# A change to a kernel

A Trainium2 kernel in raw Bass. Each change is traced through the code before it is run; then its result is given, and at the end why.

## The inputs

From the reference program:

~~~python
D_MODEL = 1024
BATCH = 1
SEQ = 512
DEPTH = 1
HEAD_DIM = 64
SC_WIDTH = D_MODEL
SC_HEADS = SC_WIDTH // HEAD_DIM
SC_WIN = 3
SSM_WIDTH = D_MODEL
SSM_HEADS = SSM_WIDTH // HEAD_DIM
SSM_GROUPS = 2
SSM_STATE = 128
SSM_CONV = 4
SSM_CHUNK = 128
SSM_GN = SSM_GROUPS * SSM_STATE
SSM_CONV_DIM = SSM_WIDTH + 2 * SSM_GN
MIX_WIDTH = SC_WIDTH + SSM_WIDTH
IN_WIDTH = 3 * SC_WIDTH + SSM_WIDTH + SSM_CONV_DIM + SSM_HEADS
IN_SPLITS = [SC_WIDTH, 2 * SC_WIDTH, 3 * SC_WIDTH, 3 * SC_WIDTH + SSM_WIDTH,
             3 * SC_WIDTH + SSM_WIDTH + SSM_CONV_DIM]
PEER_HEADS = 8
PEER_NKEYS = 128
PEER_EXPERTS = PEER_NKEYS * PEER_NKEYS
PEER_TOPK = 16
PEER_DKEY = 256
PEER_HALF = PEER_DKEY // 2
PEER_BLOCK = 128
DEEPNORM_ALPHA = (2.0 * DEPTH) ** 0.25
DEEPNORM_BETA = (8.0 * DEPTH) ** -0.25
LN_EPS = 1e-5
RMS_EPS = 1e-6
kernel_name = "hymba_conv_ssd_peer_deepnorm_adaln"
_drawn_inputs = setup_inputs
def setup_inputs(seed: int = 0) -> dict:
    key = jax.random.key(seed)
    ks = jax.random.split(key, 24)
    f32 = jnp.float32
    nrm = lambda k, shp, s: jax.random.normal(k, shp, f32) * s
    dt0 = jnp.exp(jax.random.uniform(ks[9], (DEPTH, SSM_HEADS), f32, math.log(1e-3), math.log(1e-1)))
    return {
        "x": nrm(ks[0], (BATCH, SEQ, D_MODEL), 1.0),
        "c": nrm(ks[1], (BATCH, D_MODEL), 1.0),
        "w_cond": nrm(ks[2], (DEPTH, D_MODEL, 6 * D_MODEL), 0.2 * D_MODEL ** -0.5),
        "b_cond": nrm(ks[3], (DEPTH, 6 * D_MODEL), 0.02),
        "w_in": nrm(ks[4], (DEPTH, D_MODEL, IN_WIDTH), D_MODEL ** -0.5),
        "sc_conv_w": nrm(ks[5], (DEPTH, SC_WIN, SC_WIDTH), SC_WIN ** -0.5),
        "ssm_conv_w": nrm(ks[6], (DEPTH, SSM_CONV, SSM_CONV_DIM), SSM_CONV ** -0.5),
        "ssm_conv_b": nrm(ks[7], (DEPTH, SSM_CONV_DIM), 0.02),
        "dt_bias": dt0 + jnp.log(-jnp.expm1(-dt0)),
        "a_log": jnp.log(jax.random.uniform(ks[10], (DEPTH, SSM_HEADS), f32, 1.0, 16.0)),
        "d_skip": 1.0 + nrm(ks[11], (DEPTH, SSM_HEADS), 0.02),
        "sc_norm_w": 1.0 + nrm(ks[12], (DEPTH, SC_WIDTH), 0.02),
        "ssm_norm_w": 1.0 + nrm(ks[13], (DEPTH, SSM_WIDTH), 0.02),
        "w_out": nrm(ks[14], (DEPTH, MIX_WIDTH, D_MODEL), DEEPNORM_BETA * MIX_WIDTH ** -0.5),
        "ln1_g": 1.0 + nrm(ks[15], (DEPTH, D_MODEL), 0.02),
        "ln1_b": nrm(ks[16], (DEPTH, D_MODEL), 0.02),
        "w_query": nrm(ks[17], (DEPTH, D_MODEL, PEER_HEADS * PEER_DKEY), D_MODEL ** -0.5),
        "sub_keys1": nrm(ks[18], (DEPTH, PEER_HEADS, PEER_NKEYS, PEER_HALF), PEER_HALF ** -0.5),
        "sub_keys2": nrm(ks[19], (DEPTH, PEER_HEADS, PEER_NKEYS, PEER_HALF), PEER_HALF ** -0.5),
        "expert_u": nrm(ks[20], (DEPTH, PEER_EXPERTS, D_MODEL), D_MODEL ** -0.5),
        "expert_v": nrm(ks[21], (DEPTH, PEER_EXPERTS, D_MODEL), DEEPNORM_BETA),
        "ln2_g": 1.0 + nrm(ks[22], (DEPTH, D_MODEL), 0.02),
        "ln2_b": nrm(ks[23], (DEPTH, D_MODEL), 0.02),
    }
def setup_inputs(seed=0):
    import zlib
    import numpy as np
    out = dict(_drawn_inputs(seed))
    spreads = {}
    factors = {'d_skip': 2.868, 'ln2_g': 2.82, 'ln2_b': 2.909}
    for name, (base, spread) in spreads.items():
        noise = np.random.default_rng([zlib.crc32(name.encode()), seed]).standard_normal(out[name].shape)
        drawn = base * np.exp(spread * noise) if base else spread * noise
        out[name] = __import__('jax').numpy.asarray(drawn.astype(out[name].dtype))
    for name, factor in factors.items():
        out[name] = (out[name] * factor).astype(out[name].dtype)
    return out
~~~

## The kernel

This version passes the check below. Parts that the changes do not touch are left out, as marked.

~~~python
from contextlib import ExitStack
import concourse.bass as bass
from concourse import mybir
F32 = mybir.dt.float32
F32R = mybir.dt.float32r
U32 = mybir.dt.uint32
ALU = mybir.AluOpType
ACT = mybir.ActivationFunctionType
AX_X = mybir.AxisListType.X
P = 128
T, D = 512, 1024
TT, KD = T // P, D // P
HD = 64
SH = 16
NG = 2
HPG = SH // NG
GW = HPG * HD
KX = 12
NSC = 8
K_SC, K_SSM = 3, 4
HEADS, TOPK, NKEYS = 8, 16, 128
PICKS = HEADS * TOPK
# ... lines 23 to 28 stand in the diff
            return ctx.enter_context(nc.sbuf_tensor(name, shape, dt))
        def sem(name):
            return ctx.enter_context(nc.semaphore(name))
# ... lines 32 to 42 stand in the diff
        x_c = sb("x_chunk", [P, D])
        xdt = sb("x_dt", [P, D])
# ... lines 45 to 50 stand in the diff
        conv = sb("conv_out", [P, 2, T])
        csb = sb("sc_c_copy", [P, T])
        ysq = sb("sc_square", [P, T])
        rs = sb("sc_rstd", [P, T])
        tri = sb("causal", [P, P])
        ones = sb("ones", [P, P])
        grp = sb("head_mean", [P, P])
        cact = sb("c_act", [P, 2, KD])
# ... lines 59 to 70 left out
        adt = sb("a_dt", [P, TT, SH])
        cums = sb("cums", [P, 3, TT, SH])
        ecums = sb("exp_cums", [P, 3, TT, SH])
        ssum = sb("y_square_sum", [P, 2, NG])
        with nc.sbuf_tensor("decay", [P, SH, P], F32) as decay:
            pass
# ... lines 77 to 84 stand in the diff
            "xbc_act", "dt_mm", "dt_x", "dt_exp", "dt_w", "dt_ln", "adt", "z_out", "cum_mm", "cums", "ecums",
            "c_copied", "h_used", "ysc", "ysq", "mean_mm", "mean_out", "rstd", "ysc_norm", "xtr_mm", "x_copied",
            "xdt", "xde", "xskip", "row_mm", "seg", "dexp", "cb_mm", "btm", "cbm", "weights", "st_mm", "st_out",
            "yd_mm", "yo_mm", "yo_out", "y_gated", "ysum", "yln", "yrstd", "yn", "ytr_mm", "yT", "gate_mm", "gate",
            "yhi", "ylo", "tile_mm", "out", "chain")}
        XBC0, Z0, SC0 = 0, KX, KX + NG * 4
# ... lines 91 to 96 stand in the diff
            if n < SC0:
                return a["w_z"][n - Z0]
            if n < OUT0:
                return a["w_sc"][n - SC0]
# ... lines 101 to 109 stand in the diff
            return ap[:, c, g * HPG:(g + 1) * HPG].unsqueeze(2).to_broadcast([P, HPG, HD])
        def heads(ap):
            return ap.rearrange("p (h d) -> p h d", d=HD)
        with nc.Block() as block:
            @block.sync
# ... lines 115 to 133 stand in the diff
                    if n == SC0:
                        sp.wait_ge(s["u1lo"], KD)
                        sp.dma_start(x_tm[:, :, :], a["x"].rearrange("b (c p) d -> p (b c) d", p=P))\
                            .then_inc(s["x_in"], 16)
            @block.gpsimd
            def _(pool):
                pool.memset(ident[:, :], 0.0).then_inc(s["consts"], 1)
                pool.memset(tri[:, :], 1.0).then_inc(s["consts"], 1)
                pool.memset(ones[:, :], 1.0).then_inc(s["consts"], 1)
# ... lines 143 to 154 left out
                    .then_inc(s["wdt_lo"], 1)
                def split_lo(n):
# ... lines 157 to 163 stand in the diff
                    pool.wait_ge(s["xdt"], NG * c + NG)
                    if c:
                        pool.wait_ge(s["st_mm"], NG * c)
                    for g in range(NG):
                        pool.tensor_tensor(heads(xde[:, g * GW:(g + 1) * GW]), heads(xdt[:, g * GW:(g + 1) * GW]),
                                           per_head(ecums[:, 2], c, g), ALU.mult).then_inc(s["xde"], 1)
                def skip(c):
                    for g in range(NG):
                        pool.tensor_tensor(heads(x_c[:, g * GW:(g + 1) * GW]), heads(x_c[:, g * GW:(g + 1) * GW]),
                                           rows[:, 2, g * HPG:(g + 1) * HPG].unsqueeze(2).to_broadcast([P, HPG, HD]),
                                           ALU.mult).then_inc(s["xskip"], 1)
# ... lines 175 to 190 left out
            def _(act):
# ... lines 192 to 201 left out
                act.activation(cact[:, 1, :], cact[:, 0, :], ACT.Silu).then_inc(s["cact"], 1)
                act.wait_ge(s["wdt_in"], 16)
                act.activation(wdthi[:, :, :], wdt[:, :, :], ACT.Copy).then_inc(s["wdt_hi"], 1)
                act.wait_ge(s["par_in"], 16 * 9)
# ... lines 206 to 215 stand in the diff
                    act.wait_ge(s["u1"], k + 1)
                    act.activation(u1hi[:, k, :], xT[:, k, :], ACT.Copy).then_inc(s["u1hi"], 1)
# ... lines 218 to 222 left out
                for m in range(KX):
                    split_hi(XBC0 + m + 1) if m else None
                    act.wait_ge(s["unit"], XBC0 + m + 1)
                    if m >= 2:
                        act.wait_ge(s["conv_done"], m - 1)
                    act.activation(pad[:, m % 2, K_SSM - 1:], bank[m % 4][:, :], ACT.Copy).then_inc(s["xbc_copied"], 1)
# ... lines 229 to 232 left out
                for n in range(Z0, SC0):
                    if n > Z0:
                        split_hi(n + 1)
                    if (n - Z0) % 4 == 3:
                        half = (n - Z0) // 4
                        act.wait_ge(s["unit"], n + 1)
                        if n == SC0 - 1:
                            split_hi(SC0 + 1)
                        for c in range(TT):
                            act.activation(zs[:, c, half * 512:(half + 1) * 512], bank[c][:, :], ACT.Silu)\
                                .then_inc(s["z_out"], 1)
# ... lines 244 to 249 left out
                def sc_rstd(j):
                    act.wait_ge(s["mean_mm"], j + 1)
                    if j:
                        act.wait_ge(s["ysc_norm"], j)
                    act.activation(rs[:, :], bank[5][:, :], ACT.Ln, bias=eps_rms).then_inc(s["mean_out"], 1)
                    act.wait_ge(s["mean_out"], j + 1)
                    act.activation(rs[:, :], rs[:, :], ACT.Exp, scale=-0.5).then_inc(s["rstd"], 1)
                def chunk_copies(c):
                    for g in range(NG):
# ... lines 259 to 262 left out
                        act.activation(x_c[:, g * 512:(g + 1) * 512], bank[3 + g][:, :], ACT.Copy)\
                            .then_inc(s["x_copied"], 1)
# ... lines 265 to 267 left out
                    act.activation(btm[:, :], bank[5][:, 0:NG * P], ACT.Copy).then_inc(s["btm"], 1)
                def decays(c):
                    for q in range(4):
                        act.wait_ge(s["seg"], 4 * c + q + 1)
                        act.activation(decay[:, 4 * q:4 * q + 4, :], decay[:, 4 * q:4 * q + 4, :], ACT.Exp)\
                            .then_inc(s["dexp"], 1)
                def chunk_rstd(c):
                    act.wait_ge(s["y_gated"], c + 1)
                    for g in range(NG):
                        act.activation(x_c[:, g * GW:(g + 1) * GW], y[:, g * GW:(g + 1) * GW], ACT.Square,
                                       accum_out=ssum[:, 0, g:g + 1]).then_inc(s["ysum"], 1)
                    act.wait_ge(s["ysum"], NG * c + NG)
                    if c:
                        act.wait_ge(s["yn"], c)
                    act.activation(ssum[:, 1, :], ssum[:, 0, :], ACT.Ln, scale=1.0 / GW, bias=eps_rms)\
                        .then_inc(s["yln"], 1)
                    act.wait_ge(s["yln"], c + 1)
# ... lines 285 to 303 stand in the diff
                    act.activation(ysq[:, :], ymixT[:, j, :], ACT.Square).then_inc(s["ysq"], 1)
                    if j == 0:
                        act.wait_ge(s["cums"], 2)
# ... lines 307 to 314 stand in the diff
                        .then_inc(s["gate"], 1)
                def split_y(k):
                    if k >= NSC:
                        act.wait_ge(s["yT"], NG * TT)
                    act.wait_ge(s["ysc_norm"], min(k + 1, NSC))
                    if k >= 2:
# ... lines 321 to 326 stand in the diff
                    split_y(k)
            @block.vector
            def _(dve):
                links = [0]
                def link(ins):
                    links[0] += 1
                    ins.then_inc(s["chain"], 1)
                    dve.wait_ge(s["chain"], links[0])
                link(dve.memset(eps_tile[:, 0:1], RMS_EPS))
                link(dve.memset(eps_tile[:, 1:2], LN_EPS))
# ... lines 337 to 349 stand in the diff
                    ins.then_inc(s["cond_sum"], 1)
                for i in range(CA):
                    sum_cond(i)
                dve.wait_ge(s["par_in"], 16 * 9)
                dve.wait_ge(s["cond_mm"], CA)
                dve.tensor_tensor(cond[:, 0:CA], bank[5][:, 0:CA], bcond[:, 0:CA], ALU.add).then_inc(s["cond_out"], 1)
# ... lines 356 to 362 left out
                for k in range(KD):
                    dve.tensor_scalar(xT[:, k, :], xT[:, k, :], cond[:, 8 + k:9 + k], cond[:, k:k + 1],
                                      ALU.mult, ALU.add).then_inc(s["u1"], 1)
# ... lines 366 to 385 left out
                dve.tensor_scalar(dtb[:, 5], dtb[:, 0], -1.0, None, ALU.mult).then_inc(s["dt_x"], 1)
# ... lines 387 to 391 left out
                dve.wait_ge(s["cond_mm"], CA + CB)
                dve.tensor_tensor(cond[:, CA:48], bank[5][:, CA:48], bcond[:, CA:48], ALU.add).then_inc(s["cond_out"], 1)
# ... lines 394 to 409 left out
                dve.tensor_scalar(adt[:, :, :], dtb[:, 5], -1.0, None, ALU.mult).then_inc(s["adt"], 1)
# ... lines 411 to 414 left out
                dve.tensor_tensor(cums[:, 2], cums[:, 1], cums[:, 0], ALU.subtract).then_inc(s["cums"], 1)
                def sc_conv(j):
# ... lines 417 to 423 stand in the diff
                    for k in range(K_SC):
                        src = pad[:, j % 2, K_SSM - K_SC + k:K_SSM - K_SC + k + T]
                        if k == 0:
                            link(dve.tensor_scalar(o, src, scw[:, j, 0:1], None, ALU.mult))
                        else:
                            link(dve.scalar_tensor_tensor(out=o, in0=src, scalar=scw[:, j, k:k + 1], in1=o,
# ... lines 430 to 450 stand in the diff
                        for r in range(4):
                            h = 4 * q + r
                            ins = dve.tensor_scalar(decay[:, h, :], bank[6 + q % 2][:, r * P:(r + 1) * P],
                                                    cums[:, 0, c, h:h + 1], 0.0, ALU.subtract, ALU.min)
                        ins.then_inc(s["seg"], 1)
# ... lines 456 to 477 left out
                def part2(c):
                    if c < TT - 1:
                        state_update(c, 0)
                    if c:
                        dve.wait_ge(s["ytr_mm"], NG * c)
                        for g in range(NG):
                            dve.wait_ge(s["yo_mm"], NG * (c - 1) + g + 1)
                            dve.tensor_tensor(heads(y[:, g * GW:(g + 1) * GW]), heads(bank[6 + g][:, :]),
                                              per_head(ecums[:, 0], c, g), ALU.mult).then_inc(s["yo_out"], 1)
                        dve.wait_ge(s["yo_out"], NG * c)
                        for g in range(NG):
                            dve.wait_ge(s["yd_mm"], NG * c + g + 1)
                            yg = y[:, g * GW:(g + 1) * GW]
                            link(dve.tensor_tensor(yg, yg, bank[3 + g][:, :], ALU.add))
                    else:
                        for g in range(NG):
                            dve.wait_ge(s["yd_mm"], g + 1)
                            link(dve.tensor_copy(y[:, g * GW:(g + 1) * GW], bank[3 + g][:, :]))
                    dve.wait_ge(s["xskip"], NG * c + NG)
                    link(dve.tensor_tensor(y[:, :], y[:, :], x_c[:, :], ALU.add))
                    dve.tensor_tensor(y[:, :], y[:, :], zs[:, c, :], ALU.mult).then_inc(s["y_gated"], 1)
                    if c < TT - 1:
                        state_update(c, 1)
                def chunk_norm(c):
                    dve.wait_ge(s["yrstd"], c + 1)
                    link(dve.tensor_scalar(y[:, 0:GW], y[:, 0:GW], ssum[:, 1, 0:1], None, ALU.mult))
                    dve.tensor_scalar(y[:, GW:D], y[:, GW:D], ssum[:, 1, 1:2], None, ALU.mult).then_inc(s["yn"], 1)
                def part3(c):
                    for g in range(NG):
                        dve.wait_ge(s["ytr_mm"], NG * c + g + 1)
                        dve.tensor_tensor(ymixT[:, 8 + 4 * g:12 + 4 * g, cs(c)],
                                          bank[3 + g][:, :].rearrange("p (j t) -> p j t", t=P),
# ... lines 510 to 538 stand in the diff
                    dve.wait_ge(s["tile_mm"], c + 1)
                    for h in range(2):
                        hs = slice(h * 512, (h + 1) * 512)
                        link(dve.tensor_tensor(y[:, hs], bank[2 * c + h][:, :], state[:, hs], ALU.mult))
# ... lines 543 to 545 left out
                    dve.wait_ge(s["out"], c + 1)
            @block.tensor
# ... lines 548 to 555 stand in the diff
                    for k in range(KD):
                        ks = slice(k * P, (k + 1) * P)
                        if each_k:
                            each_k(k)
                        pe.matmul(bank[b][:, :], whi[:, n % 2, ks], u1hi[:, k, :], start=(k == 0), stop=False)
                        pe.matmul(bank[b][:, :], whi[:, n % 2, ks], u1lo[:, k, :], start=False, stop=False)
# ... lines 562 to 567 stand in the diff
                    if m >= 4:
                        pe.wait_ge(s["xbc_copied"], m - 3)
# ... lines 570 to 577 stand in the diff
                        for left, right in ((u1hi, wdthi), (u1hi, wdtlo), (u1lo, wdthi)):
                            ins = pe.matmul(bank[4][:, c * SH:(c + 1) * SH], left[:, k, cs(c)], right[:, k, :],
                                            start=(k == 0 and right is wdthi and left is u1hi),
                                            stop=(k == KD - 1 and left is u1lo))
                ins.then_inc(s["dt_mm"], 1)
                for n in range(Z0, SC0):
                    q = (n - Z0) % 4
                    pe.wait_ge(s["lo"], n + 1)
                    for c in range(TT):
                        if q == 0:
                            if n == Z0:
                                pe.wait_ge(s["xbc_copied"], KX - 3 + c)
                            else:
                                pe.wait_ge(s["z_out"], c + 1)
                        for k in range(2):
                            kk = 2 * q + k
                            for left, right in ((u1hi, whi), (u1hi, wlo), (u1lo, whi)):
                                ins = pe.matmul(bank[c][:, :], left[:, kk, cs(c)],
                                                right[:, n % 2, k * 512:(k + 1) * 512],
# ... lines 597 to 603 stand in the diff
                    if j % 2 == 0:
                        pe.wait_ge(s["btm"], j // 2 + 1)
                        pe.wait_ge(s["cbm"], j // 2 + 1)
# ... lines 607 to 621 stand in the diff
                        for j in range(4):
                            ins = pe.transpose(bank[3 + g][:, j * P:(j + 1) * P], xbcT[:, 4 * g + j, cs(c)], ident[:, :])
                        ins.then_inc(s["xtr_mm"], 1)
                    pe.wait_ge(s["mean_out"], 2 * c) if c else pe.wait_ge(s["cond_out"], 2)
                    for g in range(NG):
                        pe.transpose(bank[5][:, g * P:(g + 1) * P], xbcT[:, 8 + g, cs(c)], ident[:, :])
                    for g in range(NG):
# ... lines 629 to 646 stand in the diff
                def part2(c):
                    pe.wait_ge(s["mean_out"], 2 * c + 1)
                    if c < TT - 1:
                        pe.wait_ge(s["xde"], NG * c + NG)
                        chunk_state(c, 0)
                    pe.wait_ge(s["xdt"], NG * c + NG)
                    if c:
                        pe.wait_ge(s["seg"], 4 * c + 4)
                        for g in range(NG):
                            pe.wait_ge(s["st_out"], NG * (c - 1) + g + 1)
                            pe.matmul(bank[6 + g][:, :], xbcT[:, 10 + g, cs(c)], state[:, g * GW:(g + 1) * GW],
                                      start=True, stop=True).then_inc(s["yo_mm"], 1)
                    for g in range(NG):
                        pe.wait_ge(s["weights"], NG * c + g + 1)
                        for r in range(HPG):
                            h = g * HPG + r
                            ins = pe.matmul(bank[3 + g][:, r * HD:(r + 1) * HD], decay[:, h, :],
                                            xdt[:, h * HD:(h + 1) * HD], start=True, stop=True)
                        ins.then_inc(s["yd_mm"], 1)
                    if c < TT - 1:
                        pe.wait_ge(s["st_out"], NG * c + 1)
                        chunk_state(c, 1)
                def part3(c):
                    pe.wait_ge(s["yn"], c + 1)
                    for g in range(NG):
                        for j in range(4):
# ... lines 673 to 697 stand in the diff
                    ins = pe.matmul(bank[6 + m // 4][:, (m % 4) * P:(m % 4 + 1) * P],
# ... lines 699 to 718 stand in the diff
                        ins.then_inc(s["unit"], 1)
def wait(eng, sem, value):
    if not (isinstance(value, int) and value <= 0):
        eng.wait_ge(sem, value)
# ... lines 723 to 727 left out
def router(nc, a, x_tm, cond, ident, eps_tile, h_dram, g_dram):
    with ExitStack() as ctx:
        def sb(name, shape, dt=F32):
            return ctx.enter_context(nc.sbuf_tensor(name, shape, dt))
        def sem(name):
            return ctx.enter_context(nc.semaphore(name))
        bank = [ctx.enter_context(nc.psum_tensor(f"rt_bank{i}", [P, 512], F32)) for i in range(8)]
# ... lines 735 to 738 left out
        raw = sb("u_raw", [P, 4, KD * P])
        whi = sb("u_hi", [P, 2, KD * P], F32R)
        wlo = sb("u_lo", [P, 2, KD * P], F32R)
# ... lines 742 to 764 left out
        loaded = [sem(f"r_loaded{i}") for i in range(4)]
        h_saved = [sem(f"h_saved{i}") for i in range(2)]
        g_saved = [sem(f"g_saved{i}") for i in range(2)]
        s = {n: sem("r_" + n) for n in (
# ... lines 769 to 783 left out
        with nc.Block() as block:
            @block.sync
            def _(sp):
                for r, name in enumerate(("ln1_g", "ln1_b")):
                    sp.dma_start(lnr[:, r, :], a[name][0, :].partition_broadcast(P)).then_inc(s["rows_in"], 16)
                sp.dma_start(keys[:, :, :], a["keysT"]).then_inc(s["keys_in"], 16)
                def load(n, u, g):
                    slot = (n if isinstance(n, int) else u) % 4
                    wait(sp, s["lo"], n - 3)
                    sp.dma_start(raw[:, slot, :], chunk_dram(n).rearrange("p k e -> p (k e)"))\
                        .then_inc(loaded[slot], 16)
# ... lines 795 to 797 left out
            def _(pool):
                pool.iota(iota[:, :], [[1, NKEYS]], base=0, channel_multiplier=0,
                          allow_small_or_imprecise_dtypes=True).then_inc(s["iota"], 1)
                def split_lo(n, u, g):
                    slot = (n if isinstance(n, int) else u) % 4
                    pool.wait_ge(s["hi"], n + 1)
                    wait(pool, s["h_mm"], n - 1)
                    pool.tensor_tensor(wlo[:, slot % 2, :], raw[:, slot, :], whi[:, slot % 2, :].bitcast(F32),
                                       ALU.subtract).then_inc(s["lo"], 1)
# ... lines 807 to 809 left out
            def _(act):
# ... lines 811 to 816 left out
                for k in range(KD):
# ... lines 818 to 822 left out
                    act.activation(u2hi[:, k, :], u2f[:, k % 2, :], ACT.Copy).then_inc(s["hi_u2"], 1)
                def split_hi(n, u, g):
                    slot = (n if isinstance(n, int) else u) % 4
                    act.wait_ge(loaded[slot], (n // 4) * 16 + 16 if isinstance(n, int) else (n + (4 - slot)) * 4)
                    wait(act, s["h_mm"], n - 1)
                    act.activation(whi[:, slot % 2, :], raw[:, slot, :], ACT.Copy).then_inc(s["hi"], 1)
                def query_out(n):
                    act.wait_ge(s["h_mm"], n + 1)
                    if n == 0:
                        act.wait_ge(s["lo_u2"], KD)
                    act.activation(qT[:, n, :], bank[n % 2][:, :], ACT.Copy).then_inc(s["h_act"], 1)
# ... lines 834 to 878 left out
            def _(dve):
                links = [0]
                def link(ins, base=0):
                    links[0] += 1
                    ins.then_inc(s["chain"], 1)
                    dve.wait_ge(s["chain"], base + links[0])
# ... lines 885 to 925 left out
                with dve.Fori(0, TT) as c:
# ... lines 927 to 952 left out
                    dve.tensor_tensor(
                        pk[:, 2, bass.ds(c, 1), :].rearrange("p c (h k) -> p (c h) k", k=TOPK), tv[:, :, :],
                        tv[:, :, 0:1].to_broadcast([P, HEADS, TOPK]), ALU.subtract).then_inc(s["shifted"], 1)
# ... lines 956 to 987 left out
            def _(pe):
# ... lines 989 to 994 left out
                pe.wait_ge(s["lo_u2"], KD)
                pe.wait_ge(s["u2f"], KD)
# ... lines 997 to 1036 left out
def experts(nc, a, x_tm, cond, ident, eps_tile, h_dram, g_dram, out):
    with ExitStack() as ctx:
        def sb(name, shape, dt=F32):
            return ctx.enter_context(nc.sbuf_tensor(name, shape, dt))
        def sem(name):
            return ctx.enter_context(nc.semaphore(name))
        bank = [ctx.enter_context(nc.psum_tensor(f"ex_bank{i}", [P, 512], F32)) for i in range(8)]
# ... lines 1044 to 1070 left out
        with nc.Block() as block:
# ... lines 1072 to 1119 left out
            def _(dve):
# ... lines 1121 to 1135 left out
                def link(ins):
                    links[0] += 1
                    ins.then_inc(s["chain"], 1)
                    dve.wait_ge(s["chain"], links[0])
# ... lines 1140 to 1187 left out
        def sb(name, shape):
            return ctx.enter_context(nc.sbuf_tensor(name, shape, F32))
# ... lines 1190 to 1232 left out
~~~

## The check

Each version is built for the chip and then run in the instruction-level simulator with its race detector on. The run must end, and the outputs must be finite and agree with the reference within bounds. A version can fail by a data race, a semaphore race, a deadlock, NaN or inf, wrong values, a read of memory that it has not written, or a refusal by the build. The simulator fills memory that was never written with NaN and refuses most reads of bytes that still belong to an earlier tile.

## Change 1, to the kernel above

~~~diff
--- before.py
+++ after.py
@@ -23,6 +23,8 @@
 LN_EPS, RMS_EPS = 1e-5, 1e-6
 ALPHA = 2.0 ** 0.25
 FLOOR = -3.0e38
+RAW = 4
+CSLOTS = 8
 def mixer(nc, a, x_tm, cond, ident, eps_tile):
     with ExitStack() as ctx:
         def sb(name, shape, dt=F32):
@@ -32,11 +34,9 @@
         bank = [ctx.enter_context(nc.psum_tensor(f"mix_bank{i}", [P, 512], F32)) for i in range(8)]
         u1hi = sb("u1_hi", [P, KD, T], F32R)
         u1lo = sb("u1_lo", [P, KD, T], F32R)
-        raw = sb("w_raw", [P, 3, D])
+        raw = sb("w_raw", [P, RAW, D])
         whi = sb("w_hi", [P, 2, D], F32R)
         wlo = sb("w_lo", [P, 2, D], F32R)
-        craw = sb("w_cond_raw", [P, 2, D])
-        csum = sb("cond_sum", [P, 2, P])
         xbcT = sb("xbcT", [P, KX, T])
         ymixT = sb("ymixT", [P, 16, T])
         zs = sb("z_silu", [P, TT, D])
@@ -45,6 +45,8 @@
         xde = sb("x_dt_end", [P, D])
         state = sb("ssm_state", [P, D])
         y = sb("y_chunk", [P, D])
+        craw = ymixT[:, 0:2 * CSLOTS, :].rearrange("p (s h) t -> p s (h t)", h=2)
+        csum = state[:, :].rearrange("p (s n) -> p s n", n=P)
         btm = sb("b_tokens", [P, NG * P])
         cbm = sb("cb_masked", [P, NG, P])
         pad = sb("conv_in", [P, 2, T + K_SSM - 1])
@@ -77,8 +79,8 @@
         yhi = sb("ymix_hi", [P, 2, T], F32R)
         ylo = sb("ymix_lo", [P, 2, T], F32R)
         xT = x_tm[:, :, :].rearrange("p c d -> p (c d)").rearrange("p (k t) -> p k t", t=T)
-        loaded = [sem(f"w_loaded{i}") for i in range(3)]
-        c_loaded = [sem(f"cond_loaded{i}") for i in range(2)]
+        loaded = [sem(f"w_loaded{i}") for i in range(RAW)]
+        c_loaded = [sem(f"cond_loaded{i}") for i in range(CSLOTS)]
         s = {n: sem("m_" + n) for n in (
             "xT_in", "x_in", "wdt_in", "c_in", "par_in", "consts", "pads_zero", "cact", "cond_sum", "cond_mm",
             "cond_out", "u1", "u1hi", "u1lo", "hi", "lo", "unit", "wdt_hi", "wdt_lo", "xbc_copied", "conv_done",
@@ -91,6 +93,7 @@
         OUT0 = SC0 + 3 * NSC
         UNITS = OUT0 + 16
         CA, CB = 16, 32
+        CX = CB // 2
         def unit_dram(n):
             if n < Z0:
                 return a["w_xbc"][n]
@@ -101,9 +104,13 @@
             return a["w_out"][n - OUT0]
         def cond_units_at(n):
             if n < KX:
-                return range(CA + n, CA + n + 1)
-            first = CA + KX + (n - KX) * 20 // 8
-            return range(first, CA + KX + (n - KX + 1) * 20 // 8)
+                return range(CA + CX * n // KX, CA + CX * (n + 1) // KX)
+            rest = CB - CX
+            return range(CA + CX + rest * (n - KX) // (SC0 - KX), CA + CX + rest * (n - KX + 1) // (SC0 - KX))
+        def on_pe(i):
+            return i < CA and i % 3 == 1
+        def sums(i):
+            return sum(not on_pe(u) for u in range(i + 1))
         def cs(c):
             return slice(c * P, (c + 1) * P)
         def per_head(ap, c, g):
@@ -115,19 +122,19 @@
             def _(sp):
                 sp.dma_start(cact[:, 0, :], a["cT"]).then_inc(s["c_in"], 16)
                 def load_cond(i):
-                    if i >= 2:
-                        sp.wait_ge(s["cond_sum"], i - 1)
-                    sp.dma_start(craw[:, i % 2, :], a["w_cond"][i].rearrange("p k n -> p (k n)"))\
-                        .then_inc(c_loaded[i % 2], 16)
+                    if i >= CSLOTS:
+                        sp.wait_ge(s["cond_mm"], i - CSLOTS + 1)
+                    sp.dma_start(craw[:, i % CSLOTS, :], a["w_cond"][i].rearrange("p k n -> p (k n)"))\
+                        .then_inc(c_loaded[i % CSLOTS], 16)
                 for i in range(CA):
                     load_cond(i)
-                    if i == 0:
+                    if i == CSLOTS - 1:
                         sp.dma_start(xT, a["xT"]).then_inc(s["xT_in"], 16)
                 for n in range(UNITS):
-                    if n >= 3:
-                        sp.wait_ge(s["lo"], n - 2)
-                    sp.dma_start(raw[:, n % 3, :], unit_dram(n).rearrange("p k n -> p (k n)"))\
-                        .then_inc(loaded[n % 3], 16)
+                    if n >= RAW:
+                        sp.wait_ge(s["lo"], n - RAW + 1)
+                    sp.dma_start(raw[:, n % RAW, :], unit_dram(n).rearrange("p k n -> p (k n)"))\
+                        .then_inc(loaded[n % RAW], 16)
                     if n < SC0:
                         for i in cond_units_at(n):
                             load_cond(i)
@@ -157,7 +164,7 @@
                     pool.wait_ge(s["hi"], n + 1)
                     if n >= 2:
                         pool.wait_ge(s["unit"], n - 1)
-                    pool.tensor_tensor(wlo[:, n % 2, :], raw[:, n % 3, :], whi[:, n % 2, :].bitcast(F32),
+                    pool.tensor_tensor(wlo[:, n % 2, :], raw[:, n % RAW, :], whi[:, n % 2, :].bitcast(F32),
                                        ALU.subtract).then_inc(s["lo"], 1)
                 def leaving(c):
                     pool.wait_ge(s["ecums"], 1)
@@ -206,10 +213,10 @@
                 def split_hi(n):
                     if n >= UNITS:
                         return
-                    act.wait_ge(loaded[n % 3], 16 * (n // 3 + 1))
+                    act.wait_ge(loaded[n % RAW], 16 * (n // RAW + 1))
                     if n >= 2:
                         act.wait_ge(s["unit"], n - 1)
-                    act.activation(whi[:, n % 2, :], raw[:, n % 3, :], ACT.Copy).then_inc(s["hi"], 1)
+                    act.activation(whi[:, n % 2, :], raw[:, n % RAW, :], ACT.Copy).then_inc(s["hi"], 1)
                 split_hi(0)
                 split_hi(1)
                 for k in range(KD):
@@ -285,19 +292,21 @@
                     act.activation(ssum[:, 1, :], ssum[:, 1, :], ACT.Exp, scale=-0.5).then_inc(s["yrstd"], 1)
                 for j in range(NSC):
                     n = SC0 + 3 * j
-                    if j:
-                        sc_rstd(j - 1)
+                    if j % 2:
+                        decays(j // 2)
+                    elif j:
+                        chunk_rstd(j // 2 - 1)
                     split_hi(n + 2)
                     act.wait_ge(s["unit"], n + 1)
                     if j:
                         act.wait_ge(s["h_used"], j)
-                    act.activation(csb[:, :], bank[1][:, :], ACT.Copy).then_inc(s["c_copied"], 1)
+                    act.activation(csb[:, :], bank[0][:, :], ACT.Copy).then_inc(s["c_copied"], 1)
+                    if j:
+                        sc_rstd(j - 1)
                     split_hi(n + 3)
-                    if j % 2:
-                        decays(j // 2)
-                    elif j:
-                        chunk_rstd(j // 2 - 1)
                     split_hi(n + 4)
+                    if j == NSC - 1:
+                        chunk_rstd(TT - 1)
                     act.wait_ge(s["ysc"], j + 1)
                     if j:
                         act.wait_ge(s["mean_mm"], j)
@@ -307,8 +316,6 @@
                         act.activation(ecums[:, :, :, :], cums[:, :, :, :], ACT.Exp).then_inc(s["ecums"], 1)
                     if j % 2 == 0:
                         chunk_copies(j // 2)
-                sc_rstd(NSC - 1)
-                chunk_rstd(TT - 1)
                 for h in range(2):
                     act.wait_ge(s["gate_mm"], h + 1)
                     act.activation(state[:, h * 512:(h + 1) * 512], bank[6 + h][:, :], ACT.Copy)\
@@ -321,6 +328,7 @@
                         act.wait_ge(s["unit"], OUT0 + k - 1)
                     act.activation(yhi[:, k % 2, :], ymixT[:, k, :], ACT.Copy).then_inc(s["yhi"], 1)
                 split_y(0)
+                sc_rstd(NSC - 1)
                 split_y(1)
                 for k in range(2, 16):
                     split_hi(OUT0 + k)
@@ -337,13 +345,15 @@
                 dve.memset(pad[:, :, 0:K_SSM - 1], 0.0).then_inc(s["pads_zero"], 1)
                 dve.wait_ge(s["cact"], 1)
                 def sum_cond(i):
-                    dve.wait_ge(c_loaded[i % 2], 16 * (i // 2 + 1))
-                    if i >= 2:
-                        dve.wait_ge(s["cond_mm"], i - 1)
-                    o = csum[:, i % 2, :]
-                    link(dve.tensor_scalar(o, craw[:, i % 2, 0:P], cact[:, 1, 0:1], None, ALU.mult))
+                    if on_pe(i):
+                        return
+                    dve.wait_ge(c_loaded[i % CSLOTS], 16 * (i // CSLOTS + 1))
+                    if i >= CSLOTS:
+                        dve.wait_ge(s["cond_mm"], i - CSLOTS + 1)
+                    o = csum[:, i % CSLOTS, :]
+                    link(dve.tensor_scalar(o, craw[:, i % CSLOTS, 0:P], cact[:, 1, 0:1], None, ALU.mult))
                     for k in range(1, KD):
-                        ins = dve.scalar_tensor_tensor(out=o, in0=craw[:, i % 2, k * P:(k + 1) * P],
+                        ins = dve.scalar_tensor_tensor(out=o, in0=craw[:, i % CSLOTS, k * P:(k + 1) * P],
                                                        scalar=cact[:, 1, k:k + 1], in1=o, op0=ALU.mult, op1=ALU.add)
                         if k < KD - 1:
                             link(ins)
@@ -417,7 +427,7 @@
                     n = SC0 + 3 * j
                     dve.wait_ge(s["unit"], n + 2)
                     dve.wait_ge(s["c_copied"], j + 1)
-                    dve.tensor_tensor(pad[:, j % 2, K_SSM - 1:], bank[2][:, :], csb[:, :], ALU.mult)\
+                    dve.tensor_tensor(pad[:, j % 2, K_SSM - 1:], bank[1][:, :], csb[:, :], ALU.mult)\
                         .then_inc(s["h_used"], 1)
                     dve.wait_ge(s["h_used"], j + 1)
                     o = conv[:, j % 2, :]
@@ -430,21 +440,22 @@
                                                           op0=ALU.mult, op1=ALU.add))
                 def sc_out(j):
                     dve.wait_ge(s["unit"], SC0 + 3 * j + 3)
-                    dve.tensor_tensor(ymixT[:, j, :], bank[0][:, :], conv[:, j % 2, :], ALU.mult)\
+                    dve.tensor_tensor(ymixT[:, j, :], bank[2][:, :], conv[:, j % 2, :], ALU.mult)\
                         .then_inc(s["ysc"], 1)
                 def sc_norm(j):
                     dve.wait_ge(s["rstd"], j + 1)
                     dve.scalar_tensor_tensor(out=ymixT[:, j, :], in0=ymixT[:, j, :], scalar=scn[:, j:j + 1],
                                              in1=rs[:, :], op0=ALU.mult, op1=ALU.mult).then_inc(s["ysc_norm"], 1)
                 def part1(c):
-                    for g in range(NG):
-                        dve.wait_ge(s["x_copied"], NG * c + g + 1)
-                        if c:
-                            dve.wait_ge(s["yd_mm"], NG * c)
-                            dve.wait_ge(s["xde"], NG * c)
-                        dve.tensor_tensor(heads(xdt[:, g * GW:(g + 1) * GW]), heads(x_c[:, g * GW:(g + 1) * GW]),
-                                          per_head(dt, c, g), ALU.mult).then_inc(s["xdt"], 1)
                     for q in range(4):
+                        if q == 2:
+                            for g in range(NG):
+                                dve.wait_ge(s["x_copied"], NG * c + g + 1)
+                                if c:
+                                    dve.wait_ge(s["xde"], NG * c)
+                                dve.tensor_tensor(heads(xdt[:, g * GW:(g + 1) * GW]),
+                                                  heads(x_c[:, g * GW:(g + 1) * GW]),
+                                                  per_head(dt, c, g), ALU.mult).then_inc(s["xdt"], 1)
                         dve.wait_ge(s["row_mm"], 4 * c + q + 1)
                         if c:
                             dve.wait_ge(s["yd_mm"], NG * c)
@@ -510,29 +521,31 @@
                                           ssn[:, 4 * g:4 * g + 4].unsqueeze(2).to_broadcast([P, 4, P]), ALU.mult)\
                             .then_inc(s["yT"], 1)
                 for j in range(NSC):
-                    if j:
-                        sc_norm(j - 1)
-                    sc_conv(j)
                     if j % 2:
                         chunk_weights(j // 2)
                     elif j:
                         chunk_norm(j // 2 - 1)
+                        part3(j // 2 - 1)
+                    sc_conv(j)
+                    if j:
+                        sc_norm(j - 1)
+                    if j % 2:
+                        part2(j // 2)
                     sc_out(j)
                     if j % 2 == 0:
-                        if j:
-                            part3(j // 2 - 1)
                         part1(j // 2)
-                    else:
-                        part2(j // 2)
-                sc_norm(NSC - 1)
-                chunk_norm(TT - 1)
-                part3(TT - 1)
-                for k in range(16):
+                def split_y(k):
                     dve.wait_ge(s["yhi"], k + 1)
                     if k >= 2:
                         dve.wait_ge(s["unit"], OUT0 + k - 1)
                     dve.tensor_tensor(ylo[:, k % 2, :], ymixT[:, k, :], yhi[:, k % 2, :].bitcast(F32), ALU.subtract)\
                         .then_inc(s["ylo"], 1)
+                chunk_norm(TT - 1)
+                split_y(0)
+                part3(TT - 1)
+                sc_norm(NSC - 1)
+                for k in range(1, 16):
+                    split_y(k)
                 dve.wait_ge(s["x_in"], 16)
                 dve.wait_ge(s["gate"], 2)
                 for c in range(TT):
@@ -548,8 +561,15 @@
             def _(pe):
                 pe.wait_ge(s["consts"], 8)
                 def cond_column(i):
-                    pe.wait_ge(s["cond_sum"], i + 1)
-                    pe.matmul(bank[5][:, i:i + 1], csum[:, i % 2, :], ones[:, 0:1], start=True, stop=True)\
+                    if on_pe(i):
+                        pe.wait_ge(c_loaded[i % CSLOTS], 16 * (i // CSLOTS + 1))
+                        for k in range(KD):
+                            ins = pe.matmul(bank[5][:, i:i + 1], craw[:, i % CSLOTS, k * P:(k + 1) * P],
+                                            cact[:, 1, k:k + 1], start=(k == 0), stop=(k == KD - 1))
+                        ins.then_inc(s["cond_mm"], 1)
+                        return
+                    pe.wait_ge(s["cond_sum"], sums(i))
+                    pe.matmul(bank[5][:, i:i + 1], csum[:, i % CSLOTS, :], ones[:, 0:1], start=True, stop=True)\
                         .then_inc(s["cond_mm"], 1)
                 def channel_unit(n, b, each_k=None):
                     pe.wait_ge(s["lo"], n + 1)
@@ -562,6 +582,7 @@
                         ins = pe.matmul(bank[b][:, :], wlo[:, n % 2, ks], u1hi[:, k, :], start=False,
                                         stop=(k == KD - 1))
                     ins.then_inc(s["unit"], 1)
+                pe.wait_ge(s["cact"], 1)
                 for i in range(CA):
                     cond_column(i)
                 for m in range(KX):
@@ -570,8 +591,9 @@
                     channel_unit(XBC0 + m, m % 4, (lambda k: pe.wait_ge(s["u1lo"], k + 1)) if m == 0 else None)
                     if m == 0:
                         pe.wait_ge(s["cond_out"], 1)
-                    for i in cond_units_at(XBC0 + m):
-                        cond_column(i)
+                    else:
+                        for i in cond_units_at(XBC0 + m - 1):
+                            cond_column(i)
                 pe.wait_ge(s["wdt_lo"], 1)
                 for c in range(TT):
                     for k in range(KD):
@@ -597,7 +619,7 @@
                                                 start=(kk == 0 and left is u1hi and right is whi),
                                                 stop=(kk == KD - 1 and left is u1lo))
                     ins.then_inc(s["unit"], 1)
-                    for i in cond_units_at(n):
+                    for i in cond_units_at(n - 1):
                         cond_column(i)
                 def sc_mean(j):
                     pe.wait_ge(s["ysq"], j + 1)
@@ -607,15 +629,27 @@
                     elif j < NSC - 1:
                         pe.wait_ge(s["st_out"], NG * (j // 2) + NG)
                     pe.matmul(bank[5][:, :], grp[:, :], ysq[:, :], start=True, stop=True).then_inc(s["mean_mm"], 1)
-                def sc_products(j):
-                    n = SC0 + 3 * j
-                    for r, (b, free) in enumerate(((1, "c_copied"), (2, "h_used"), (0, "ysc"))):
-                        if j:
-                            pe.wait_ge(s[free], j)
-                        else:
-                            pe.wait_ge(s["z_out"], TT + b + 1)
-                        channel_unit(n + r, b)
+                def sc_unit(j, r, free):
+                    if j:
+                        pe.wait_ge(s[free], j)
+                    else:
+                        pe.wait_ge(s["z_out"], TT + r + 1)
+                    channel_unit(SC0 + 3 * j + r, r)
+                def row_sums(c, q):
+                    if q >= 2:
+                        pe.wait_ge(s["seg"], 4 * c + q - 1)
+                    elif c >= 2:
+                        pe.wait_ge(s["yo_out"], NG * (c - 1))
+                    elif c == 1:
+                        pe.wait_ge(s["seg"], 4)
+                    for r in range(4):
+                        ins = pe.matmul(bank[6 + q % 2][:, r * P:(r + 1) * P],
+                                        adt[:, c, 4 * q + r:4 * q + r + 1].to_broadcast([P, P]), tri[:, :],
+                                        start=True, stop=True)
+                    ins.then_inc(s["row_mm"], 1)
                 def part1(c):
+                    row_sums(c, 0)
+                    row_sums(c, 1)
                     for g in range(NG):
                         if c:
                             pe.wait_ge(s["yT"], NG * (c - 1) + g + 1)
@@ -629,18 +663,8 @@
                         ins = pe.matmul(bank[5][:, 256 + g * P:256 + (g + 1) * P], xbcT[:, 8 + g, cs(c)],
                                         xbcT[:, 10 + g, cs(c)], start=True, stop=True)
                     ins.then_inc(s["cb_mm"], 1)
-                    for q in range(4):
-                        if q >= 2:
-                            pe.wait_ge(s["seg"], 4 * c + q - 1)
-                        elif c >= 2:
-                            pe.wait_ge(s["yo_out"], NG * (c - 1))
-                        elif c == 1:
-                            pe.wait_ge(s["seg"], 4)
-                        for r in range(4):
-                            ins = pe.matmul(bank[6 + q % 2][:, r * P:(r + 1) * P],
-                                            adt[:, c, 4 * q + r:4 * q + r + 1].to_broadcast([P, P]), tri[:, :],
-                                            start=True, stop=True)
-                        ins.then_inc(s["row_mm"], 1)
+                    row_sums(c, 2)
+                    row_sums(c, 3)
                 def chunk_state(c, g):
                     pe.matmul(bank[5][:, :], btm[:, g * P:(g + 1) * P], xde[:, g * GW:(g + 1) * GW],
                               start=True, stop=True).then_inc(s["st_mm"], 1)
@@ -673,25 +697,37 @@
                             k = 4 * g + j
                             ins = pe.transpose(bank[3 + g][:, j * P:(j + 1) * P], y[:, k * P:(k + 1) * P], ident[:, :])
                         ins.then_inc(s["ytr_mm"], 1)
+                def out_unit(k, c):
+                    w = (OUT0 + k) % 2
+                    for left, right in ((yhi, whi), (yhi, wlo), (ylo, whi)):
+                        for h in range(2):
+                            ins = pe.matmul(bank[2 * c + h][:, :], left[:, k % 2, cs(c)],
+                                            right[:, w, h * 512:(h + 1) * 512],
+                                            start=(k == 0 and left is yhi and right is whi),
+                                            stop=(k == 15 and left is ylo))
+                    return ins
+                for i in cond_units_at(SC0 - 1):
+                    cond_column(i)
                 for j in range(NSC):
+                    sc_unit(j, 0, "c_copied")
                     if j:
                         sc_mean(j - 1)
-                    sc_products(j)
                     if j == 0:
                         pe.wait_ge(s["adt"], 1)
                         for r, m in enumerate((tri, ones)):
                             pe.matmul(bank[7][:, r * TT * SH:(r + 1) * TT * SH], m[:, :],
                                       adt[:, :, :].rearrange("p c h -> p (c h)"), start=True, stop=True)\
                                 .then_inc(s["cum_mm"], 1)
+                    elif j % 2 == 0:
+                        part3(j // 2 - 1)
+                    sc_unit(j, 1, "h_used")
+                    if j == 0:
                         pe.wait_ge(s["cums"], 1)
+                    if j % 2:
+                        part2(j // 2)
+                    sc_unit(j, 2, "ysc")
                     if j % 2 == 0:
-                        if j:
-                            part3(j // 2 - 1)
                         part1(j // 2)
-                    else:
-                        part2(j // 2)
-                sc_mean(NSC - 1)
-                part3(TT - 1)
                 pe.wait_ge(s["cond_out"], 5)
                 pe.wait_ge(s["yo_out"], NG * (TT - 1))
                 for m in range(KD):
@@ -699,20 +735,22 @@
                                     cond[:, 16 + m:17 + m].to_broadcast([P, P]), ident[:, :], start=True, stop=True)
                     if m % 4 == 3:
                         ins.then_inc(s["gate_mm"], 1)
+                sc_mean(NSC - 1)
+                pe.wait_ge(s["lo"], OUT0 + 1)
+                pe.wait_ge(s["ylo"], 1)
+                out_unit(0, 0)
+                part3(TT - 1)
                 pe.wait_ge(s["gate"], 2)
+                out_unit(0, 3)
+                pe.wait_ge(s["yT"], NG * TT)
+                out_unit(0, 1)
                 pe.wait_ge(s["mean_out"], NSC)
-                pe.wait_ge(s["yT"], NG * TT)
-                for k in range(16):
+                out_unit(0, 2).then_inc(s["unit"], 1)
+                for k in range(1, 16):
                     pe.wait_ge(s["lo"], OUT0 + k + 1)
                     pe.wait_ge(s["ylo"], k + 1)
-                    w = (OUT0 + k) % 2
                     for c in range(TT):
-                        for left, right in ((yhi, whi), (yhi, wlo), (ylo, whi)):
-                            for h in range(2):
-                                ins = pe.matmul(bank[2 * c + h][:, :], left[:, k % 2, cs(c)],
-                                                right[:, w, h * 512:(h + 1) * 512],
-                                                start=(k == 0 and left is yhi and right is whi),
-                                                stop=(k == 15 and left is ylo))
+                        ins = out_unit(k, c)
                         if k == 15:
                             ins.then_inc(s["tile_mm"], 1)
                     if k < 15:
~~~

### Trace

**Step 1. Inventory.**
- Constants `RAW = 4`, `CSLOTS = 8`; `raw` goes from 3 to 4 slots.
- `craw` becomes a view of `ymixT`, `csum` a view of `state`; `loaded` has 4 semaphores, `c_loaded` 8.
- `CX`, new `cond_units_at`, `on_pe`, `sums`.
- SP: cond loads wait `cond_mm`; xT is issued at i=7; raw loads use `% RAW`. Pool and ACT splits also use `% RAW`.
- ACT: csb from bank 0; decays/chunk_rstd, sc_rstd and the tail move.
- DVE: `sum_cond` skips PE units; banks 1 and 2 for h and gate; xdt moves between q=1 and q=2; loop and tail reorder.
- PE: direct cond columns, columns one unit late, `sc_unit`, `row_sums`, `out_unit`, reordered loop and tail.

**Step 2. Shapes and space.** `ymixT[:, 0:16]` is 16×512 fp32. Pairing h=2 merges strides 512 and 1 into a contiguous 1024, so 8 slots fit exactly. `state` holds 8×128 = 1024. Removed: 8 KiB + 1 KiB. Added: 4 KiB of raw. SBUF shrinks by 5 KiB. Seven more semaphores is small against the 256 on the core, of which some are reserved, that the Trainium skill gives in its overview page.

**Step 3. Cond slots.** Load i=8 waits `cond_mm >= 1`, so column 0 is done. PE column 0 waited `cond_sum >= 1`, so DVE has read slot 0. Load 9 waits 2; column 1 is on PE and its last matmul increments `cond_mm`, so the PE reads of slot 1 are over. Last load, 47, waits 40, which covers column 39 in slot 7. DVE for i=9 waits `c_loaded[1] >= 32`; load 9 is issued only after PE saw 16, so two DMAs never share the semaphore in flight.

Can `cond_sum` be miscounted where DVE skips? PE units are 1, 4, 7, 10, 13. `sums(2)` = 2 (units 0, 2); `sums(8)` = 6 (0, 2, 3, 5, 6, 8); `sums(15)` = 11. DVE increments once for each of these. Closed.

csum slot i%8 is rewritten after `cond_mm >= i-7`, so its reader is done. Column i on PE computes sum over k of craw_k.T @ cact_k, the same sum. Operands are fp32 SBUF, output is one PSUM column, start at k=0; clearing bank 5's bits leaves older columns' data intact, as the Trainium skill's PSUM page says. `pe.wait_ge(s["cact"], 1)` covers cact.

**Step 4. Are all columns issued, and can SP block?** `cond_units_at(0)` = {16}, (6) = {24}, (11) = {30, 31}, (12) = {32, 33}, (19) = {46, 47}. PE takes 0..10 after units 1..11, 11..18 after 12..19, and 19 before the j loop: all 32. SP at n=6 blocks for column 16, issued after unit 1. At n=12 it blocks for column 25 (group 7, after unit 8). At n=19, for column 39 (group 15, after unit 16). None needs a weight not yet loaded. The DVE calls for these units are in left-out lines.

Bank 5: column 16 now comes after unit 1, after `cond_out >= 1` was waited at m=0. DVE reads 16..47 before part1(0)'s bank 5 write, which waits `cond_out >= 2`.

**Step 5. Aliases against later owners.** The first ymixT write is sc_out(0), waiting unit SC0+3, issued by PE after every column; DVE itself waited `cond_mm >= 48`. The same wait covers `state`. No craw DMA remains, since each was waited on by its consumer.

**Step 6. Raw ring.** Load n=4 waits `lo >= 1`; lo(0) follows hi(0), so both readers of slot 0 are done. ACT waits `loaded[0] >= 32` for n=4. Consistent.

**Step 7. SC banks.** r=0,1,2 use banks 0,1,2. For j=0 the waits are `z_out >= 5, 6, 7`, matching c=0,1,2 of the second half. Who frees bank 3 for the transposes of part1(0)? Unit 22 needs `lo >= 23`, hence split_hi(22), which follows the eighth z_out activation on ACT's strict FIFO queue; beyond that, csb's c_copied and DVE's ysc also stand behind it. For j≥1 c_copied, h_used, ysc release 0, 1, 2, and their readers now name exactly those banks.

**Step 8. First trip.** PE unit 20, then waits adt. Could adt need unit 21? DVE has it before the j loop; its ACT inputs are outside the fully printed ACT j loop, so before it. Then cum_mm in bank 7, unit 21, `cums >= 1`, unit 22, row_sums(0,0) and (0,1) in banks 6 and 7: bank 7 was read. DVE q=0 and q=1 need row_mm 1 and 2, then x_copied from the transposes that PE issues next. row_sums(0,2) waits seg 1. No cycle.

**Step 9. Removed wait in part1.** `yd_mm >= NG*c` stood before the xdt write. The q=0 trip performs the same wait before q=2 writes xdt. xde's wait stays. Closed by position.

**Step 10. Trips 1 and 2.** j=1, n=23: ACT decays(0), split 25, csb. PE unit 23, sc_mean(0) after btm and cbm, unit 24, part2(0), unit 25. DVE weights, conv (unit 25 count), norm(0) via rstd, part2(0), out. ACT's split_hi(27) waits unit 26, which follows part2; part2 needs DVE past sc_norm(0), whose rstd ACT issues before that split. No cycle.

j=2: ACT chunk_rstd(0) waits y_gated 1, from DVE j=1. DVE chunk_norm(0), then part3(0) waits ytr_mm. PE reaches part3(0) after unit 26 and sc_mean(1), needing ysq 2 and st_out 2, both from j=1. Then part1(1): row_sums(1,0) waits seg 4; for c=2 yo_out 2 frees banks 6/7. Bank 5 waits mean_out 2, which ACT gives after its csb copy.

**Step 11. Trip 7.** n=41: splits 43, 44, 45, then chunk_rstd(3), before ysc 8. PE part2(3) waits mean_out 7, given by sc_rstd(6) before these splits; unit 43 already has its split. DVE part2(3) gives y_gated 4. Runs through.

**Step 12. Tail.** PE gates banks 6/7 after yo_out 6, sc_mean(7) (bank 5 free by mean_out 7). ACT gate, split_y(0) with ysc_norm 1, then sc_rstd(7). DVE chunk_norm(3), split_y(0), part3(3). PE out_unit(0,0) in banks 0/1: ylo 1 stands behind c_copied and h_used. Transposes use 3/4; out_unit(0,3) waits gate 2; (0,1) in 2/3 waits yT 8; (0,2) in 4/5 waits mean_out 8 and increments unit to 45. Splits 46 and yhi slot 0 at k=2 both wait 45. Every bank starts once; k=15 increments tile_mm per c.

Pool's interleave of split_lo, leaving and skip is left out. xdt now depends only on row sums and transposes that PE issues before unit 3 of the next trip, so the printed lines give no cycle.

**Step 13. Weighing.** No fault was met. The riskiest new access is the cond DMA into `ymixT`'s bytes, closed by `sp.wait_ge(s["cond_mm"], i - CSLOTS + 1)` and by the DVE wait for `CA + CB` columns. The likely outcome is a pass; the residual risk lies in left-out Pool and DVE lines.

Verdict before the run: it passes the check (chance of passing: 85 in 100).

### Result

The version passed the check.

## Why change 1 passed

A near version deadlocked:

~~~text
DeadlockException: Deadlock detected!
simulate(): machine quiescent with 45 timeline(s) still parked — deadlock:
  core 0 I-2298: parked on SemWait { wait: SyncWait { sync_type: semaphore, id: 174, ant_name: Some("m_ytr_mm"), wait_mode: sem_ge_imm, wait_value: Some(7), wait_reg: None }, receive_overhead_ns: 7 }
  core 0 I-241: parked on SemWait { wait: SyncWait { sync_type: semaphore, id: 127, ant_name: Some("m_lo"), wait_mode: sem_ge_imm, wait_value: Some(47), wait_reg: None }, receive_overhead_ns: 0 }
[cut]
~~~

From that version to this one:

~~~diff
--- before.py
+++ after.py
@@ -535,8 +535,5 @@
                     if j % 2 == 0:
                         part1(j // 2)
-                chunk_norm(TT - 1)
-                sc_norm(NSC - 1)
-                part3(TT - 1)
-                for k in range(16):
+                def split_y(k):
                     dve.wait_ge(s["yhi"], k + 1)
                     if k >= 2:
@@ -544,4 +541,10 @@
                     dve.tensor_tensor(ylo[:, k % 2, :], ymixT[:, k, :], yhi[:, k % 2, :].bitcast(F32), ALU.subtract)\
                         .then_inc(s["ylo"], 1)
+                chunk_norm(TT - 1)
+                split_y(0)
+                part3(TT - 1)
+                sc_norm(NSC - 1)
+                for k in range(1, 16):
+                    split_y(k)
                 dve.wait_ge(s["x_in"], 16)
                 dve.wait_ge(s["gate"], 2)
~~~

The riskiest place is the new tail, where tensor-queue output work for k=0 runs ahead of the last chunk's transposes. PE executes `pe.wait_ge(s["ylo"], 1)`, then `out_unit(0, 0)`, then `part3(TT - 1)`, whose transposes raise `ytr_mm` to 7 and 8. DVE's own `part3(TT - 1)` waits for 7 (NG*3 + 0 + 1). So DVE must issue the first `ylo` before that wait. The line `split_y(0)`, between `chunk_norm(TT - 1)` and `part3(TT - 1)`, does this. It needs only `yhi` 1, which ACT gives after `ysc_norm` 1, long since reached.

In the near version every `ylo` subtraction stood after DVE's `part3(TT - 1)`. DVE waited for `ytr_mm` 7 and PE for `ylo` 1, a cycle. The message prints the wait on `m_ytr_mm` at 7. PE's `ylo` wait is not in the printed part, but follows from the code. The printed wait on `m_lo` at 47 fits SP's load of n=50 (50 - 4 + 1), a consequence: hi(46) needs `unit` 45, and PE never finishes that unit.

The deciding rule comes from the code: each queue meets its waits in program order, so a producer must not stand behind a wait that depends on its own increment. Moving `sc_norm(NSC - 1)` later is likely not what cured it, since `sc_rstd(NSC - 1)` needs neither `ylo` nor `ytr_mm`.

On a chip. No chip run of this version is shown, and a pass in the simulator leaves that open.

The trace in hindsight. The forecast was right. Step 12 carried the deciding region: it lists DVE as "chunk_norm(3), split_y(0), part3(3)" and PE's first output unit behind `ylo` 1. It never asked whether that wait and DVE's wait for `ytr_mm` 7 could form a cycle, so the decisive order was recorded but not tested.

Step 11 is false in "given by sc_rstd(6) before these splits": at j=7 ACT runs split 43, the csb copy, `sc_rstd(6)`, then splits 44 and 45. Step 12's "xdt now depends only on row sums and transposes" is too narrow: for c ≥ 1 the DVE queue also waits for `yd_mm` and for Pool's `xde` at NG*c before it writes xdt.

The recounted slots, column groups and semaphore values of steps 3, 4 and 6 hold. Pool's order and the DVE calls of `sum_cond` rested on left-out lines; the pass settles for the simulator that they close no cycle.

To carry over. When one engine's work is pulled ahead of a block that another engine waits for, check that the second engine issues the operand for the pulled-ahead work before its own wait on that block; here `ylo` 1 must precede the wait for `ytr_mm` 7.
